# A change to a kernel

A Trainium2 kernel in Tile. Each change is traced through the code before it is run; then its result is given, and at the end why.

## The inputs

From the reference program:

~~~python
D_MODEL = 1024
BATCH = 1
SEQ = 256
DEPTH = 2
CTX_LEN = 256
GRID_W = 64
HEAD_DIM = 64
GROUP_WIDTH = D_MODEL // 4
QB = 128
ROPE_THETA = 10000.0
EPS = 1e-6
NEG = -1e30
F32 = jnp.float32
A_HEADS = GROUP_WIDTH // HEAD_DIM
A_QK = HEAD_DIM // 2
A_V = HEAD_DIM
B_HEADS = GROUP_WIDTH // HEAD_DIM
B_KV_HEADS = B_HEADS // 2
C_HEADS = GROUP_WIDTH // HEAD_DIM
C_Q_RANK = (3 * D_MODEL) // 16
C_KV_RANK = D_MODEL // 8
C_NOPE = HEAD_DIM
C_ROPE = HEAD_DIM // 2
C_V = HEAD_DIM
D_HEADS = GROUP_WIDTH // HEAD_DIM
D_KV_HEADS = D_HEADS // 2
WINDOW = 128
N_EXPERTS = 16
N_EXPERT_GROUPS = 4
EXPERTS_PER_GROUP = N_EXPERTS // N_EXPERT_GROUPS
TOP_K = 2
D_EXPERT = D_MODEL // 4
ALPHA = (2 * DEPTH) ** 0.25
BETA = (8 * DEPTH) ** -0.25
IN_COLS = sum(IN_SPLITS)
kernel_name = 'hybrid_parallel_head_groups_dit_moe'
~~~

The reference program's inputs, by name, type and shape:

~~~text
x: float32 [1, 256, 1024]
c: float32 [1, 1024]
ctx: float32 [1, 256, 1024]
c_ctx: float32 [1024]
w_ada: float32 [2, 1024, 6144]
b_ada: float32 [2, 6144]
w_in: float32 [2, 1024, 2144]
w_out: float32 [2, 1024, 1024]
diff_lambda_q1: float32 [2, 32]
diff_lambda_k1: float32 [2, 32]
diff_lambda_q2: float32 [2, 32]
diff_lambda_k2: float32 [2, 32]
diff_subln_g: float32 [2, 64]
gqa_q_norm_g: float32 [2, 64]
gqa_k_norm_g: float32 [2, 64]
mla_q_norm_g: float32 [2, 192]
mla_kv_norm_g: float32 [2, 128]
mla_w_uq: float32 [2, 192, 384]
mla_w_ukv: float32 [2, 128, 512]
swa_sink: float32 [2, 4]
ln1_g: float32 [2, 1024]
ln1_b: float32 [2, 1024]
ln2_g: float32 [2, 1024]
ln2_b: float32 [2, 1024]
router_w: float32 [1024, 16]
router_bias: float32 [16]
exp_w_gate: float32 [2, 16, 1024, 256]
exp_w_up: float32 [2, 16, 1024, 256]
exp_w_down: float32 [2, 16, 256, 1024]
~~~

## The kernel

This version passes the check below. Parts that the changes do not touch are left out, as marked.

~~~python
import math
from contextlib import ExitStack, contextmanager, nullcontext
import numpy as np
import concourse.bass as bass
import concourse.tile as tile
from concourse import mybir
from concourse.masks import make_identity
F32 = mybir.dt.float32
F32R = mybir.dt.float32r
BF16 = mybir.dt.bfloat16
I32 = mybir.dt.int32
AF = mybir.ActivationFunctionType
OP = mybir.AluOpType
AX = mybir.AxisListType
PSUM = bass.MemoryType.PSUM
DRAM = bass.MemoryType.DRAM
P = 128
D = 1024
KT = D // P
DEPTH = 2
SEQ = 256
CTX = 256
GRID_W = 64
THETA = 10000.0
EPS = 1e-6
ALPHA = (2 * DEPTH) ** 0.25
BIG = 1e30
NG = 4
EPG = 4
DE = 256
XW = D + EPG
CTX_TILES, LAT_TILES = (0, 1), (2, 3)
A_SC, B_SC, C_SC, D_SC = 32 ** -0.5, 64 ** -0.5, 96 ** -0.5, 64 ** -0.5
def _rope_table(rot):
    n = rot // 4
    inv = np.float32(THETA) ** (-np.arange(n, dtype=np.float32) / np.float32(n))
    t = np.arange(SEQ)
    ar = (t // GRID_W).astype(np.float32)[:, None] * inv
    ac = (t % GRID_W).astype(np.float32)[:, None] * inv
    cos = np.concatenate([np.cos(ar), np.cos(ar), np.cos(ac), np.cos(ac)], 1)
    sin = np.concatenate([np.sin(ar), np.sin(ac)], 1)
    both = np.concatenate([cos, -sin, sin], 1).astype(np.float32)
    return both.reshape(2, P, 2 * rot).transpose(1, 0, 2)
def shape_constants():
    rope = np.concatenate([_rope_table(32), _rope_table(64)], 2)
    k = np.arange(P)
    w0 = np.where(k[None, :] <= k[:, None], 0.0, -BIG)
    w1 = np.where(k[None, :] >= k[:, None], 0.0, -BIG)
    win = np.stack([w0, w1], 1).astype(np.float32)
    rows = np.zeros((P, 8), np.float32)
    for j in range(4):
        rows[32 * j:32 * j + 32, j] = A_SC
    for j in range(2):
        rows[64 * j:64 * j + 64, 4 + j] = B_SC
    blk = np.zeros((P, P), np.float32)
    blk[:64, :64] = 1.0 / 64
    blk[64:, 64:] = 1.0 / 64
    before = (k[:, None] < k[None, :]).astype(np.float32)
    small = np.zeros((P, 64), np.float32)
    small[:, 0:4] = 4 - np.arange(4)
    small[:, 4:8] = np.arange(4)
    g = np.arange(4)
    small[:, 8:24] = (g[None, :] < g[:, None]).astype(np.float32).reshape(-1)
    small[:, 24:28] = 512 * g
    small[:, 32:36] = 128 * g
    small[:, 28:32] = np.array([0, 256, 384, 512])
    return {
        "k_rope": np.ascontiguousarray(rope.reshape(P, -1)),
        "k_iota": k[None, :].astype(np.float32),
        "k_mat": np.ascontiguousarray(np.concatenate([blk, rows, small, win.reshape(P, -1), before], 1)),
    }
IN, INP, ON, ONP = 2,0,1,1
class Bag:
    def __init__(self, **k):
        self.__dict__.update(k)
class Rows:
    def __init__(self, n, x, s, cols):
        self.n, self.x, self.s, self.cols = n, x, s, cols
class Net:
    def __init__(self, ctx, tc, I, out, dbg=None):
        self.tc, self.nc, self.I, self.out = tc, tc.nc, I, out
        self.dbg = dbg or {}
        pool = lambda name, bufs, **k: ctx.enter_context(tc.tile_pool(name=name, bufs=bufs, **k))
        self.cp = pool("const", 1)
        self.small = pool("small", 4)
        self.up = pool("u", 11)
        self.rp = pool("raw", 4)
        self.hp = pool("h", 8)
        self.pp = pool("p", 6)
        self.pj = pool("pj", 3)
        self.ps = pool("ps", 1, space=PSUM)
        self.dr = pool("dr", 1, space=DRAM)
        self.flip = 0
        self.hold = None
        self.scatters = []
    def u(self, shape, dt, name):
        return self.up.tile(shape, dt, name=name, tag="u")
    def h(self, shape, name, dt=F32):
        return self.hp.tile(shape, dt, name=name, tag="h")
    def p(self, shape, name, dt=F32):
        return self.pp.tile(shape, dt, name=name, tag="p")
    def raw(self, shape, name):
        return self.rp.tile(shape, F32, name=name, tag="raw")
    def sm(self, shape, name, dt=F32, bufs=None):
        return self.small.tile(shape, dt, name=name, bufs=bufs)
    def pa(self, name):
        return self.ps.tile([P, 512], F32, name=name, tag="a", bufs=2)
    def pw(self, name):
        return self.ps.tile([P, 512], F32, name=name, tag="w", bufs=2)
    def pt(self, name):
        return self.ps.tile([P, 4, P], F32, name=name, tag="t", bufs=2)
    def po(self, name):
        return self.ps.tile([P, 512], F32, name=name, tag="o", bufs=2)
    def show(self, name, ap):
        if name in self.dbg:
            self.nc.sync.dma_start(self.dbg[name], ap)
    def copy(self, out, in_):
        self.flip ^= 1
        (self.nc.vector.tensor_copy if self.flip else self.nc.scalar.copy)(out, in_)
    def rstd(self, ss, n, scale, name):
        nc = self.nc
        v = self.sm([P, n], name + "v")
        nc.vector.tensor_scalar(v, ss, scale, EPS, op0=OP.mult, op1=OP.add)
        r = self.sm([P, n], name + "r")
        nc.gpsimd.tensor_tensor(r, v, self.mhalf[:, :n], OP.pow)
        return r
    def ln_rows(self, x):
        nc = self.nc
        st = self.sm([P, 2, 6], "bst")
        for h in range(2):
            nc.vector.bn_stats(st[:, h, :], x[:, h * 512:(h + 1) * 512])
        mv = self.sm([P, 2], "bmv")
        nc.vector.bn_aggr(mv, st)
        return mv[:, 0:1], self.rstd(mv[:, 1:2], 1, 1.0, "ln")
    def ln_norm(self, out, x):
        mean, r = self.ln_rows(x)
        self.nc.vector.tensor_scalar(out, x, mean, r, op0=OP.subtract, op1=OP.mult)
    def ln_sums(self, x, total):
        nc = self.nc
        m = self.sm([P, 2], "lnm")
        nc.vector.tensor_scalar(m[:, 0:1], total, -1.0 / D, None, op0=OP.mult)
        nc.vector.tensor_scalar(m[:, 1:2], total, 1.0 / D, None, op0=OP.mult)
        sq = self.pj.tile([P, D], BF16, name="lnsq", tag="pj")
        ss = self.sm([P, 1], "lnss")
        self.last_sq = nc.scalar.activation(sq, x, AF.Square, bias=m[:, 0:1], accum_out=ss)
        return m[:, 1:2], self.rstd(ss, 1, 1.0 / D, "ls")
    def affine(self, out, t, x, mean, r, g, b, total=None):
        stt = self.nc.vector.scalar_tensor_tensor
        stt(t, x, mean, g, op0=OP.subtract, op1=OP.mult)
        stt(out, t, r, b, op0=OP.mult, op1=OP.add, accum_out=total)
    def split_w(self, hi, lo, src, n, eng):
        m = src.shape[1]
        for a in range(0, m, n):
            s = slice(a, a + n)
            self.nc.scalar.copy(hi[:, s], src[:, s])
            (self.nc.gpsimd if eng(a) else self.nc.vector).tensor_sub(lo[:, s], src[:, s], hi[:, s].bitcast(F32))
    def split(self, hi, lo, src, after=None):
        if after is not None:
            with self.tc.issue_after(after.ins):
                self.nc.scalar.copy(hi, src)
        else:
            self.nc.scalar.copy(hi, src)
        self.nc.vector.tensor_sub(lo, src, hi.bitcast(F32))
    def mm3(self, out, a, b, start, stop):
        mm = self.nc.tensor.matmul
        mm(out, a[0], b[0], start=start, stop=False)
        mm(out, a[0], b[1], start=False, stop=False)
        return mm(out, a[1], b[0], start=False, stop=stop)
    @contextmanager
    def ordered(self, last=None):
        cur, tc = self.nc.cur_bb, self.tc
        last = {} if last is None else last
        n0 = len(cur.bb.instructions)
        yield
        assert self.nc.cur_bb is cur
        held = {getattr(self.nc, e).engine for e in ("tensor", "vector", "scalar", "gpsimd")}
        free = {d.ins.name for d in self.scatters}
        for i in cur.bb.instructions[n0:]:
            if i.engine in held:
                if i.engine in last:
                    tc.add_manual_dep(i, last[i.engine], mybir.DependencyInfo(
                        mybir.DependencyClass.NoSync, mybir.DependencyReason.DATA), reason="in the order written")
                if i.name not in free:
                    last[i.engine] = i.name
    def consts(self):
        nc, cp, I = self.nc, self.cp, self.I
        nc.scalar.preload_act_table_set("natural_log_exp_and_others")
        self.ident = cp.tile([P, P], F32, name="ident")
        make_identity(nc, self.ident)
        cin = self.pj.tile([16, P], F32, name="cin", tag="pj")
        nc.sync.dma_start(cin[0:8, :], I["c"].rearrange("b (t p) -> (b t) p", p=P))
        nc.sync.dma_start(cin[8:16, :], I["c_ctx"].rearrange("(t p) -> t p", p=P))
        self.mhalf = cp.tile([P, 8], F32, name="mhalf")
        nc.vector.memset(self.mhalf, -0.5)
        self.eps = cp.tile([P, 1], F32, name="eps")
        nc.vector.memset(self.eps, EPS)
        self.ones_r = cp.tile([P, P], F32, name="ones_r")
        nc.vector.memset(self.ones_r, 1.0 / P)
        self.ones_b = cp.tile([P, P], BF16, name="ones_b")
        nc.vector.memset(self.ones_b, 1.0)
        e = self.pj.tile([16, P], F32, name="cexp", tag="pj")
        nc.scalar.activation(e, cin, AF.Exp, scale=-1.0)
        nc.vector.tensor_scalar_add(e, e, 1.0)
        r = self.pj.tile([16, P], F32, name="crec", tag="pj")
        nc.vector.reciprocal(r, e)
        nc.vector.tensor_mul(cin, cin, r)
        pc = self.pt("pc")
        nc.tensor.transpose(pc[:, 0, :16], cin, self.ident[:16, :16])
        self.cst = cp.tile([P, KT, 32], F32, name="cst")
        for s in range(2):
            nc.vector.tensor_copy(self.cst[:, :, 16 * s:16 * s + 16],
                                  pc[:, 0, 8 * s:8 * s + 8, None].to_broadcast([P, KT, 16]))
    def consts2(self):
        nc, cp, I = self.nc, self.cp, self.I
        self.rope = cp.tile([P, 2, 192], F32, name="rope")
        nc.scalar.dma_start(self.rope.rearrange("p a b -> p (a b)"), I["k_rope"])
        m = cp.tile([P, P + 72], F32, name="kmat")
        nc.scalar.dma_start(m, I["k_mat"][:, 0:P + 72])
        self.blk = m[:, 0:P]
        self.rowsel = m[:, P:P + 8]
        self.kc = m[:, P + 8:P + 72]
        m = self.pj.tile([P, 3 * P], F32, name="kmat2", tag="pj")
        nc.scalar.dma_start(m, I["k_mat"][:, P + 72:4 * P + 72])
        self.win = cp.tile([P, 2, P], BF16, name="win")
        nc.gpsimd.tensor_copy(self.win.rearrange("p a b -> p (a b)"), m[:, 0:2 * P])
        self.before = cp.tile([P, P], BF16, name="before")
# ... lines 227 to 237 left out
    def ada_load(self, l, i, ks, al=None):
        nc, I = self.nc, self.I
        ts = []
        for k in ks:
            t = al([P, 4, 512], F32, "adaw") if al else self.raw([P, 4, 512], "adaw")
            nc.sync.dma_start(t.rearrange("p j n -> p (j n)"),
                              I["w_ada"][l, k * P:(k + 1) * P, i * 2048:(i + 1) * 2048])
            ts.append(t)
# ... lines 246 to 257 left out
    def ada_lead(self, l, h, mod):
        nc, I = self.nc, self.I
        acc = []
        def unit(u):
            if not acc:
                acc.append(self.po("adaacc"))
            t = self.raw([P, 2, 2, 512], "adaw")
# ... lines 265 to 276 left out
    def ada_lead_end(self, l, h, acc, mod):
# ... lines 278 to 291 left out
        k = slice(4 * h, 4 * h + 4)
# ... lines 293 to 302 left out
    def ada_units(self, l, i):
        acc = []
        def unit(k):
            if not acc:
                acc.append(self.po("adaacc"))
# ... lines 308 to 311 left out
    def ada_split(self, l, i):
        k0, acc, ts = KT // 2, [], []
        def unit(k):
            if not acc:
                acc.append(self.po("adaacc"))
# ... lines 317 to 323 left out
        def run():
            acc.append(self.po("adaacc"))
# ... lines 326 to 340 left out
        src = self.adaD[l, s, i, 2 * half:2 * half + 2].rearrange("(o j) n -> o (j n)", o=1)
# ... lines 342 to 353 left out
        n = src.free_size()
        nk = n // 256
        for j in range(nk):
            nc.vector.tensor_scalar(t[:, j * 256:(j + 1) * 256], src[:, j * 256:(j + 1) * 256],
                                    mod[:, 1, k + j, st:st + 1], mod[:, 0, k + j, st:st + 1], op0=OP.mult, op1=OP.add)
        h, lw = (xT[a][k // 4][:, k % 4:k % 4 + nk, c0:c0 + 256] for a in range(2))
        t3 = t[:, :n].rearrange("p (a b) -> p a b", a=nk)
        nc.scalar.copy(h, t3)
        (nc.vector if (k // 2) % 2 else nc.gpsimd).tensor_sub(lw, t3, h.bitcast(F32))
    def norm_T(self, x, tiles, dst):
        nc = self.nc
        xn = [self.p([P, D], "xn") for _ in tiles]
        for n, i in enumerate(tiles):
            self.ln_norm(xn[n], x[i])
        for k in range(0, KT, 2):
            ps = self.pt("xT")
            for j in range(4):
                nc.tensor.transpose(ps[:, j, :], xn[j % 2][:, (k + j // 2) * P:(k + j // 2 + 1) * P], self.ident)
            dst(k, ps.rearrange("p a b -> p (a b)"))
    def unit_rows(self, out, x, mean, r):
        nc = self.nc
        nb = self.sm([P, 1], "nb")
        nc.vector.tensor_scalar(nb, mean, r, -1.0, op0=OP.mult, op1=OP.mult)
        nc.scalar.activation(out, x, AF.Identity, scale=r, bias=nb)
    def next_norm(self, x, total):
        mean, r = self.ln_sums(x, total)
        xn = self.p([P, D], "xn")
        self.unit_rows(xn, x, mean, r)
        return xn
    def next_xT(self, xT, xn, i, mod):
        nc = self.nc
        s = 0 if i in LAT_TILES else 1
        c = slice(i * P, (i + 1) * P)
        for h in range(2):
            ps = self.pt("xT")
            t = self.pj.tile([P, 4, P], F32, name="xm", tag="pj")
            for k in range(4):
                kk = 4 * h + k
                nc.tensor.transpose(ps[:, k, :], xn[:, kk * P:(kk + 1) * P], self.ident)
            for k in range(4):
                kk = 4 * h + k
                a, b = mod[:, 1, kk, s:s + 1], mod[:, 0, kk, s:s + 1]
                if k % 2:
                    nc.scalar.activation(t[:, k, :], ps[:, k, :], AF.Identity, scale=a, bias=b)
                else:
                    nc.vector.tensor_scalar(t[:, k, :], ps[:, k, :], a, b, op0=OP.mult, op1=OP.add)
            nc.scalar.copy(xT[0][h][:, :, c], t)
            (nc.vector if h else nc.gpsimd).tensor_sub(xT[1][h][:, :, c], t, xT[0][h][:, :, c].bitcast(F32))
    def hold_xT(self, xs, tiles):
        held = [self.h([P, 4, 256], "xnT") for _ in range(2)]
        self.norm_T(xs, tiles, lambda k, ps: self.copy(
            held[k // 4][:, k % 4:k % 4 + 2, :].rearrange("p a b -> p (a b)"), ps))
        return held
    def release_xT(self, xT, held, mod, h):
        for k in range(4 * h, 4 * h + 4, 2):
            for st, tiles in ((1, CTX_TILES), (0, LAT_TILES)):
                self.xT_out(xT, k, tiles[0] * P, held[st][k // 4][:, k % 4:k % 4 + 2, :].rearrange("p a b -> p (a b)"), mod, st)
    def w_half(self, l, segs, h, wide=False):
        W = self.I["w_in"][l]
        width = sum(n for _, n in segs)
        t = self.raw([P, 4, width], "wraw")
        o = 0
        for c0, n in segs:
            d = self.nc.sync.dma_start(t[:, :, o:o + n],
                                   W[h * 512:(h + 1) * 512, c0:c0 + n].rearrange("(t p) n -> p t n", p=P))
            o += n
# ... lines 420 to 435 stand in the diff
    def project(self, xT, W, tiles, width, post, alone=False):
        units = []
        for n, i in enumerate(tiles):
            units += self.project_units(xT, W, i, width, post, self.pa if alone and n % 2 else self.pw)
        self.fill(units, len(units))
    def project_units(self, xT, W, i, width, post, al):
        out = []
        def unit(h):
            if h == 0:
                out.append(al("pw"))
            self.project_half(out[0], xT, [w[2 * h:2 * h + 2] for w in W], i, width, h)
            if h == 1:
                post(i, out[0])
        return [lambda h=h: unit(h) for h in range(2)]
    def project_half(self, out, xT, W, i, width, h):
        for k in range(4):
            self.mm3(out[:, :width], (xT[0][h][:, k, i * P:(i + 1) * P], xT[1][h][:, k, i * P:(i + 1) * P]),
                     [w[k // 2][:, k % 2, :] for w in W], h == 0 and k == 0, h == 1 and k == 3)
    def project_T(self, out, xT, W, c0, t0, n, h):
        if h == 0:
            out.append(self.pw("pwT"))
        for k in range(4):
            self.mm3(out[0][:, :n], [w[2 * h + k // 2][:, k % 2, c0:c0 + P] for w in W],
                     (xT[0][h][:, k, t0:t0 + n], xT[1][h][:, k, t0:t0 + n]),
                     h == 0 and k == 0, h == 1 and k == 3)
    def do_rope(self, out, src, n, rot, lat, swap=False):
        nc = self.nc
        o = 0 if rot == 32 else 64
        tab = self.rope[:, lat, o:o + 2 * rot]
        hf = rot // 4
        cos = tab[:, None, 0:rot].to_broadcast([P, n, rot])
        a = self.pj.tile([P, 256], F32, name="ropa", tag="pja", bufs=2)
        a = a[:, :n * rot].rearrange("p (v h x f) -> p v h x f", v=n, h=2, x=2)
        s5 = src.rearrange("p v (h x f) -> p v h x f", h=2, x=2)
        for x in range(2):
            sn = tab[:, rot + x * rot // 2:rot + (x + 1) * rot // 2].rearrange("p (h f) -> p h f", h=2)
            nc.vector.tensor_mul(a[:, :, :, x, :], s5[:, :, :, 1 - x, :], sn[:, None].to_broadcast([P, n, 2, hf]))
        m = self.pj.tile([P, 256], F32, name="ropm", tag="pjm", bufs=1)
        m = m[:, :n * rot].rearrange("p (v r) -> p v r", v=n)
        nc.vector.tensor_mul(m, src, cos)
        a = a.rearrange("p v h x f -> p v (h x f)")
        if swap:
            out, m, a = self.swapped(out), self.by2(m), self.by2(a)
        nc.vector.tensor_add(out, m, a)
    @staticmethod
    def swapped(t):
        return t.rearrange("p (j s) d -> p s j d", s=2)
    @staticmethod
    def by2(t):
        return t.rearrange("p (s j) d -> p s j d", s=2)
    def head_norm(self, src, n, g, out=None):
        nc = self.nc
        sq = self.pj.tile([P, 256], F32, name="hsq", tag="pja", bufs=2)
        sq = sq[:, :n * 64].rearrange("p (v d) -> p v d", v=n)
        nc.scalar.activation(sq, src, AF.Square)
        ss = self.sm([P, 4], "hss")
        nc.vector.tensor_reduce(ss[:, :n], sq, axis=AX.X, op=OP.add)
        r = self.rstd(ss[:, :n], n, 1.0 / 64, "hn")
        t = self.pj.tile([P, 256], F32, name="hnt", tag="pjb", bufs=2)
        t = t[:, :n * 64].rearrange("p (v d) -> p v d", v=n)
        nc.vector.tensor_mul(t, src, r[:, :n, None].to_broadcast([P, n, 64]))
        gb = g[:, None, :].to_broadcast([P, n, 64])
        if out is None:
            nc.gpsimd.tensor_mul(t, t, gb)
        else:
            nc.gpsimd.tensor_mul(self.swapped(out), self.by2(t), self.by2(gb))
        return t
    def qs(self, i):
        return slice((i - self.q0) * P, (i - self.q0 + 1) * P)
# ... lines 505 to 530 left out
        src = ps[:, 0:256].rearrange("p (v d) -> p v d", v=8)
# ... lines 532 to 540 left out
    def post_BDkv(self, i, ps):
# ... lines 542 to 558 left out
        sl = slice(i * P, (i + 1) * P)
# ... lines 560 to 572 left out
        src = ps[:, 0:256].rearrange("p (v d) -> p v d", v=8)
# ... lines 574 to 596 left out
        src = ps[:, 0:256].rearrange("p (v d) -> p v d", v=4)
# ... lines 598 to 675 left out
        nc, I, cp = self.nc, self.I, self.cp
# ... lines 677 to 710 left out
        self.wukv = cp.tile([P, 512], F32, name="wukv")
        nc.scalar.dma_start(self.wukv, I["mla_w_ukv"][l])
    def front(self, l, xT, first, fill):
# ... lines 714 to 730 left out
        W = {}
        def load(n, segs):
            W[n] = self.w_chunk(l, segs)
        def units(n, tiles, width, post):
            return [f for i in tiles for f in self.project_units(xT, W[n], i, width, post, self.pw)]
        def mix(a, n):
            out, b = [], [fill.pop(0) for _ in range(min(n, len(fill)))]
            while a or b:
                if a and (not b or len(a) >= len(b)):
                    out.append(a.pop(0))
                else:
                    out.append(b.pop(0))
# ... lines 743 to 754 left out
        def work_D():
            kv = [lambda h=h: self.project_T(pc, xT, W["c"], 0, 0, 512, h) for h in range(2)]
            kv.append(lambda: self.post_ckv(pc[0]))
            if l == 0:
                return take(4)+kv+take(4)+wo
            kr = [lambda h=h: self.project_T(pr, xT, W["c"], 32, 0, 256, h) for h in range(2)]
            kr.append(lambda: self.post_krT(pr[0]))
# ... lines 762 to 783 left out
    def probs(self, t):
# ... lines 785 to 790 left out
        t.P = self.p([P, 2, 512], "P")
        t.nm = nm = self.sm([P, 2], "nm")
        S = []
        for j in range(2):
            s, nk = self.scores(*qk(j), i, kind == "D")
            S.append(s)
# ... lines 797 to 835 left out
    def values(self, g):
# ... lines 837 to 840 left out
        if not g.o:
            g.o.append(self.po("oT"))
# ... lines 843 to 856 left out
        oT, src = self.oT[g.kind], g.o[0][:, :n]
# ... lines 858 to 861 left out
            t = self.pj.tile([P, 512], F32, name="on", tag="pj")
# ... lines 863 to 869 left out
            self.nsink = self.sm([P, 4], "nsink")
            self.nc.vector.tensor_scalar_mul(self.nsink, self.sink, -1.0)
        n = self.nq
        if n == 512:
            self.oT[kind] = self.u([P, 2, 2, n], F32R, "oT")
        elif kind in "AD":
            t = self.u([P, 2, 2, 2, n], F32R, "oT")
            self.oT[kind] = t[:, 0]
            self.oT["B" if kind == "A" else "C"] = t[:, 1]
    def attend(self, l, phases):
        steps = []
        for kind, work, before in phases:
            new = []
            for p in range(2):
                o = []
                for tiles in self.groups:
                    g = Bag(kind=kind, p=p, tiles=tiles, PT={}, o=o)
                    new += [Bag(kind=kind, p=p, group=g, i=i, js=js, start=None)
                            for i in tiles for js in ([(0,), (1,)] if kind == "A" else [(0, 1)])]
            new[0].start = lambda kind=kind, before=before: self.attend_start(kind, before)
            for n, t in enumerate(new):
                t.work, t.left = work, max(len(new) - n - 0, 1)
            steps += new
        due, last, jobs = {}, {}, []
        at = lambda n, f, *a: due.setdefault(n, []).append(lambda: f(*a))
        for n in range(len(steps) + 5):
            t, b = (steps[m] if 0 <= m < len(steps) else None for m in (n, n - 1))
            if t and t.start:
                t.start()
                jobs = t.work()
            with self.ordered(last):
                if t:
                    self.probs(t)
                for f in due.pop(n, []):
                    f()
                if b:
                    self.turn(b)
                    g = b.group
                    if b.i == g.tiles[-1] and 1 in b.js:
                        at(n + 1, self.values, g)
                        if g.tiles is self.groups[-1]:
                            m = n + 2
                            if g.kind == "A":
                                at(m, self.head_square, g)
                            at(m + (g.kind == "A"), self.head_out, g)
                if t:
                    self.normalise(t)
            if t:
                self.fill(jobs, -(-len(jobs) // t.left))
    def residual(self, x, y, gate, out, mul=None, sums=False):
        nc = self.nc
        mul = mul or nc.vector.tensor_mul
        tot = self.sm([P, 4], "restot", bufs=8) if sums else None
        for h in range(2):
            s = slice(h * 512, (h + 1) * 512)
            t = self.pj.tile([P, 512], F32, name="rest", tag="pj")
            mul(t, y[h], gate[:, s])
            nc.vector.scalar_tensor_tensor(out[:, s], x[:, s], ALPHA, t, op0=OP.mult, op1=OP.add,
                                           **({"accum_out": tot[:, h:h + 1]} if sums else {}))
        if sums:
            nc.vector.tensor_tensor(tot[:, 2:3], tot[:, 0:1], tot[:, 1:2], OP.add)
            return tot, self.ln_sums(out, tot[:, 2:3])
    def load_w_out(self, l):
        self.W = W = [[None] * 2 for _ in range(2)]
        for n in range(2):
            for h in range(2):
# ... lines 936 to 951 stand in the diff
        streams = (0, 1) if T == 4 else (0,)
        self.g1 = self.bc_ada(l, 1, 0, streams)
        self.ln = self.bc_pair("ln1_g", "ln1_b", l)
        if T == 4:
            self.sh2 = self.bc_ada(l, 1, 1, streams, self.raw)
            self.sc2 = self.bc_ada(l, 2, 0, streams, self.raw)
        else:
            t = self.u([P, 2, D], F32, "shsc")
            self.sh2, self.sc2 = self.bc_row(t[:, 0:1], l, 0, 1, 1), self.bc_row(t[:, 1:2], l, 0, 2, 0)
        self.ready = []
        self.route_start(T)
        if T == 4:
            ahead, run, rest = self.ada_late
            ahead()
        toks = [Rows(n, xs[i], 0 if i in LAT_TILES else 1, self.qs(i)) for n, i in enumerate(tiles)]
        end = toks[-1]
        with self.ordered():
            for n, k in enumerate(toks):
                p = toks[n - 1] if n else None
                self.out_half(k, W, 0, "AB")
                if n:
                    self.rows_turn(p)
                    self.rows_affine(p, 0)
                    self.rows_scale(p)
                    if n > 1:
                        self.route_gate(toks[n - 2])
                    self.rows_affine(p, 1)
                    self.rows_sums(p, 3)
                    if n == 3:
                        self.route_choose(0)
                    if n == T - 1:
                        self.rows_scale(p)
                self.out_half(k, W, 0, "CD")
                self.rows_residual(k, 0)
                if n:
                    if n < T - 1:
                        self.rows_scale(p)
                    self.rows_modulate(p, n < T - 1)
                    if n == 3:
                        self.weave(self.route_weights(0))
                self.out_half(k, W, 1)
                if n and k is not end:
                    self.rows_logits(p)
                self.rows_residual(k, 1)
                if k is not end:
                    self.rows_sums(k, 2)
            p = toks[-2]
            self.rows_stats(end)
            self.rows_scaled(p)
            self.rows_logits(p)
            if T == 4:
                self.route_count(0)
            self.rows_turn(end)
            if T == 4:
                self.weave(self.route_slot(0))
                self.route_send(0)
            self.rows_logits(end)
            self.rows_affine(end, 0)
            self.route_gate(p)
            self.rows_affine(end, 1)
            self.rows_stats(end, True)
            self.rows_shifted(p)
            self.rows_modulate(end)
            self.route_gate(end)
            n0 = T - 2
            self.route_choose(n0)
# ... lines 1018 to 1028 left out
        if T == 2:
            self.ready.append(self.expert_weights(l, 0, late=True))
    def out_half(self, k, W, c, kinds="ABCD"):
        if kinds[0] == "A":
            k.y = (self.pa if c else self.pw)("pwo")
        for kind in kinds:
            m = "ABCD".index(kind)
            for p in range(2):
                a = [self.oT[kind][:, p, q, k.cols] for q in range(2)]
                self.mm3(k.y, a, W[c][m // 2][2 * (m % 2) + p], m == 0 and p == 0, m == 3 and p == 1)
    def rows_residual(self, k, c):
        s = slice(c * 512, c * 512 + 512)
# ... lines 1041 to 1069 left out
    def rows_scale(self, k):
        k.r.append(self.rstd(k.ss, 1, 1.0 / D, "ls"))
    def rows_affine(self, k, c):
        stt = self.nc.vector.scalar_tensor_tensor
        if c == 0:
            k.h = (self.h if k.n == 3 else self.raw if k.n == 2 else self.p)([P, XW], "hx")
# ... lines 1076 to 1082 left out
    def rows_modulate(self, k, full=True):
        nc = self.nc
        self.hx.append(k.h)
# ... lines 1086 to 1093 left out
    def rows_turn(self, k):
        k.yT = []
        for q in range(2):
# ... lines 1097 to 1101 left out
            k.yT.append(yT)
# ... lines 1103 to 1111 left out
        nc, I, T = self.nc, self.I, len(self.qt)
# ... lines 1113 to 1118 left out
        at = {}
# ... lines 1120 to 1173 left out
        self.scatters, self.hx, self.slots = [], [], {}
# ... lines 1175 to 1195 left out
    def route_choose(self, n0):
        nc, kc, ar = self.nc, self.kc, self.ar
        tt, ts, red = nc.vector.tensor_tensor, nc.vector.tensor_scalar, self.red
        two = slice(n0, n0 + 2)
# ... lines 1200 to 1252 left out
    def route_slot(self, n0):
        nc, kc, ar = self.nc, self.kc, self.ar
        tt = nc.vector.tensor_tensor
        two, pc = slice(n0, n0 + 2), self.pc
        val, slot, pick = self.val[:, two, :], ar(2), ar(2, 4)
        self.slots[n0] = slot
# ... lines 1259 to 1262 left out
    def route_send(self, n0):
        for q in range(2):
# ... lines 1265 to 1269 left out
            self.scatters.append(d)
# ... lines 1271 to 1317 left out
        stt(nx, over, float(P), nx, op0=OP.is_gt, op1=OP.add)
# ... lines 1319 to 1321 left out
        stt(xbase, xb, float(P), cap, op0=OP.mult, op1=OP.subtract)
        nc.vector.tensor_scalar_add(xbase, xbase, float(nb * P))
        tt(dlt, base, xbase, OP.subtract)
        bT = lambda a: a[:, None, :].to_broadcast([P, T, 4])
        val, pre, slot = ar(T, 4), ar(T, 4), ar(T)
        tt(pre, self.val, bT(kc[:, 24:28]), OP.subtract)
        tt(val, pre, bT(cap), OP.is_lt)
        tt(val, val, bT(dlt), OP.mult)
        tt(val, val, bT(xbase), OP.add)
        tt(val, val, pre, OP.add)
        tt(val, val, self.ogb, OP.mult)
        self.red(slot, val, OP.add)
        self.yslot = self.small.tile([P, 4], I32, name="yslot", bufs=1)
        nc.vector.tensor_copy(self.yslot[:, :T], slot)
        x1, row, m5 = ar(4), ar(4), ar(5)
        self.red(m5[:, 0:1], nx, OP.add)
        for x in range(2):
            tt(x1, xb, nx, OP.add)
            ts(x1, x1, float(x), None, op0=OP.is_gt)
            stt(x1, xb, float(x), x1, op0=OP.is_le, op1=OP.mult)
            stt(row, xb, -float(P), cap, op0=OP.mult, op1=OP.add)
            stt(row, row, float(x * P), kc[:, 24:28], op0=OP.add, op1=OP.add)
            stt(row, row, 1.0, x1, op0=OP.mult, op1=OP.mult, accum_out=m5[:, 3 + x:4 + x])
            stt(x1, x1, 1.0, iota4, op0=OP.mult, op1=OP.mult, accum_out=m5[:, 1 + x:2 + x])
        nc.vector.tensor_copy(self.metai[:, 8:13], m5)
    def block_in(self, row0, al, eng=None):
        nc = self.nc
        xb = al([P, XW], "xb")
        (eng or nc.scalar).dma_start(xb, self.X[row0:row0 + P, :] if isinstance(row0, int) else self.X[bass.ds(row0, P), :])
        hl = self.u([P, 2, KT, P], F32R, "xbhl")
        hi, lo = hl[:, 0], hl[:, 1]
        for q in range(2):
            pt = self.pt("xbp")
            for k in range(4):
                nc.tensor.transpose(pt[:, k, :], xb[:, (4 * q + k) * P:(4 * q + k + 1) * P], self.ident)
            self.split(hi[:, 4 * q:4 * q + 4, :], lo[:, 4 * q:4 * q + 4, :], pt)
        gt = self.sm([P, 4], "gt", bufs=8)
        nc.gpsimd.tensor_copy(gt, xb[:, D:XW])
        return hi, lo, gt
    def block_pick(self):
        nc = self.nc
        oh = [self.ar(P) for _ in range(2)]
        for n in range(2):
            self.picked = nc.vector.tensor_scalar(oh[n], self.iota, self.slots[0][:, n:n + 1], None, op0=OP.is_equal)
        hl = self.u([P, 2, KT, P], F32R, "xbhl")
        hi, lo = hl[:, 0], hl[:, 1]
        for q in range(2):
            pt = self.pt("xbp")
            for k in range(4):
                for n in range(2):
                    nc.tensor.matmul(pt[:, k, :], self.hx[n][:, (4 * q + k) * P:(4 * q + k + 1) * P], oh[n],
                                     start=(n == 0), stop=(n == 1))
            self.split(hi[:, 4 * q:4 * q + 4, :], lo[:, 4 * q:4 * q + 4, :], pt)
        pg = self.pa("gtp")
        for n in range(2):
            nc.tensor.matmul(pg[:, :4], oh[n], self.hx[n][:, D:XW], start=(n == 0), stop=(n == 1))
        gt = self.sm([P, 4], "gt", bufs=8)
        nc.vector.tensor_copy(gt, pg[:, :4])
        return hi, lo, gt
    def weight(self, t, w, e, *idx):
        self.nc.sync.dma_start(t, w[(e, *idx)] if isinstance(e, int) else
                               w[(bass.ds(e, 1), *idx)].rearrange("o p t n -> (o p) t n"))
    def split2(self, hi, lo, src, cut, after):
        with self.tc.issue_after(after.ins) if after else nullcontext():
            self.nc.scalar.copy(hi, src)
        n = src.shape[1]
        for eng, a, b in ((self.nc.vector, 0, cut), (self.nc.gpsimd, cut, n)):
# ... lines 1389 to 1397 stand in the diff
        I, W, Wd = self.I, [], []
        if rare:
            gu = [x[l].rearrange("e (h t p) n -> e h p t n", p=P, t=2) for x in (I["exp_w_gate"], I["exp_w_up"])]
            for h in range(4):
                t = self.h([P, 2, 512], "egu")
                for c in range(2):
                    self.weight(t[:, :, 256 * c:256 * c + 256], gu[c], e, h)
                W += self.quarter(t, "egu", 2, None)
            dn = I["exp_w_down"][l].rearrange("e (t p) (c n) -> e t p c n", p=P, c=2)
            for f in range(2):
                t = self.h([P, 2, 512], "edn")
                self.weight(t, dn, e, f)
                Wd += self.quarter(t, "edn", 2, None)
            return W, Wd
        for h in range(2):
            W += self.weights_in(l, e, h, after)
            if h == 0 and between:
                between()
        t = self.raw([P, 2, D], "edn")
        self.weight(t, I["exp_w_down"][l].rearrange("e (t p) n -> e p t n", p=P), e)
        t = t.rearrange("p f (c n) -> p (f c) n", c=2)
# ... lines 1419 to 1430 stand in the diff
        ys = [[self.po("y0"), self.po("y1")] if b == 0 else [self.pw("y2"), self.pw("y3")] for b in range(len(yrows))]
        for j in range(EPG):
            W, Wd = ready.pop(0) if ready else self.expert_weights(l, grp * EPG + j, after if j < 2 else None, rare)
            if j == 2 and ahead:
                ahead()
            for b, (hi, lo, gt) in enumerate(blocks):
                ps = self.pa("pgu")
                for h in range(2):
                    for k in range(4):
                        kk = 4 * h + k
                        self.mm3(ps, (hi[:, kk, :], lo[:, kk, :]), W[kk], kk == 0, kk == KT - 1)
                th = self.pj.tile([P, 256], F32, name="th", tag="pja", bufs=2)
                self.tanh_x = nc.scalar.activation(th, ps[:, 0:256], AF.Tanh, scale=0.5)
                ac = self.pj.tile([P, 256], F32, name="ac", tag="pjb", bufs=2)
                nc.vector.scalar_tensor_tensor(ac, th, 1.0, ps[:, 0:256], op0=OP.add, op1=OP.mult)
                nc.vector.scalar_tensor_tensor(ac, ac, gt[:, j:j + 1], ps[:, 256:512], op0=OP.mult, op1=OP.mult)
                pt = self.pt("acp")
                for f in range(2):
                    nc.tensor.transpose(pt[:, f, :], ac[:, f * P:(f + 1) * P], self.ident)
                ah = self.pj.tile([P, 2, P], F32R, name="ah", tag="pjd", bufs=2)
                alo = self.pj.tile([P, 2, P], F32R, name="alo", tag="pjl", bufs=1)
                self.split(ah, alo, pt[:, 0:2, :])
                for n in range(2):
                    for f in range(2):
                        self.mm3(ys[b][n], (ah[:, f, :], alo[:, f, :]),
                                 Wd[2 * f + n],
                                 j == 0 and f == 0, j == EPG - 1 and f == 1)
        for b, r in enumerate(yrows):
            yo = al([P, D], "yo")
            for n in range(2):
                self.copy(yo[:, n * 512:(n + 1) * 512], ys[b][n])
            nc.scalar.dma_start(self.Y[r:r + P, :], yo)
    def moe(self, l, xs, tiles, mod):
        nc, tc = self.nc, self.tc
        T = len(tiles)
        ET = mybir.EngineType
        load = lambda c, hi, **k: nc.values_load(self.metai[0:1, c:c + 1], min_val=0, max_val=hi,
                                                 skip_runtime_bounds_check_because="worked out on the chip", **k)
        top = 16 * P - P
        streams = (0, 1) if T == 4 else (0,)
        if T == 4:
            grp = [load(r, 3, engines=[ET.SP]) for r in range(NG)]
            base = [load(4 + r, 12 * P, engines=[ET.Activation if r else ET.SP]) for r in range(NG)]
            xrows = [[b, b + P] if r == 0 else [b] for r, b in enumerate(base)]
        else:
            grp = range(NG)
            xrows = [[4 * P * g] for g in grp]
        row = 0
        blocks = []
        enter = lambda: blocks.append(self.blocks_in(xrows[0], eng=nc.sync if T == 4 else None))
        if T == 4:
            self.ready.append(self.expert_weights(l, grp[0] * EPG, between=enter))
        else:
            blocks.append([self.block_pick()])
            W, dn = self.ready[0]
            self.ready[0] = W, dn(self.picked)
        for r in range(NG):
            ahead = (lambda: blocks.append(self.blocks_in(xrows[r + 1]))) if r < NG - 1 else None
            rows = [row + P * c for c in range(len(xrows[r]))]
            self.experts(l, grp[r], blocks[r], rows, self.last_tanh if T == 4 else self.picked, ahead=ahead, ready=self.ready)
            row = rows[-1] + P
            if r == 0:
                self.route_slots()
        g2 = self.bc_ada(l, 2, 1, streams)
        ln = self.bc_pair("ln2_g", "ln2_b", l)
        if mod is not None:
# ... lines 1497 to 1509 left out
        for n, i in enumerate(tiles):
# ... lines 1511 to 1514 left out
            ygs.append(yg)
# ... lines 1516 to 1541 left out
    def load_x(self, tiles, after=None):
        xs = {}
        with self.tc.issue_after(after.ins) if after else nullcontext():
# ... lines 1545 to 1561 left out
        held = {1: self.hold_xT(xs, CTX_TILES), 0: self.hold_xT(xs, LAT_TILES)}
# ... lines 1563 to 1598 left out
    def zero_fill(self):
        nc = self.nc
        z = self.raw([P, XW], "zero")
# ... lines 1602 to 1610 left out
def body(tc, I, out, dbg=None):
    with ExitStack() as ctx:
        Net(ctx, tc, I, out, dbg).run()
def kernel(**inputs):
# ... lines 1615 to 1619 left out
    I = {k[3:-5]: nc.dram_tensor(k, a.shape, mybir.dt.from_np(a.dtype), kind="ExternalInput").ap()
# ... lines 1621 to 1626 left out
~~~

## The check

Each version is built for the chip and then run in the instruction-level simulator with its race detector on. The run must end, and the outputs must be finite and agree with the reference within bounds. A version can fail by a data race, a semaphore race, a deadlock, NaN or inf, wrong values, a read of memory that it has not written, or a refusal by the build. The simulator fills memory that was never written with NaN and refuses most reads of bytes that still belong to an earlier tile. Tile gives a tile its slot at its first write; tiles of one tag take their slots in the order in which the code first writes them, while other ready work may be reordered; a deadlock over slots is found when the kernel is built. The race detector takes semaphore waits and drains, with what follows from them, as order. Queue order serves between TensorE's matmuls and transposes, except in the row-tile case below; on another engine it does not order a compute instruction's write after an earlier compute instruction's read, whatever the distance. It also counts as data races, when nothing orders them, two engines on one PSUM bank and 32-partition quadrant, reads included; two matmuls from different row tiles of one tiling mode into one bank and quadrant; and two Pool instructions in which different Q7 cores both read or both write the same 16 partitions, the cores being counted from each operand's start partition. A wait on an engine's compute instruction covers its earlier compute instructions. Most reads of SBUF or PSUM bytes last written under another tensor's name are refused, padding included.

## Change 1, to the kernel above

~~~diff
--- before.py
+++ after.py
@@ -420,16 +420,16 @@
             if self.hold:
                 self.wait_for(d, self.hold)
         self.hold = None
-        his, los = [], []
+        lo = t.bitcast(F32R)
         if wide:
-            hl = [self.u([P, 4, width], F32R, n) for n in ("whi", "wlo")]
-            self.split2(hl[0], hl[1], t, 3, None)
-            return [[a[:, 0:2], a[:, 2:4]] for a in hl]
+            hi = self.u([P, 4, width], F32R, "whi")
+            self.split2(hi, lo, t, 3, None)
+            return [[a[:, 0:2], a[:, 2:4]] for a in (hi, lo)]
+        his = []
         for q in range(2):
             his.append(self.h([P, 2, width], "whi", F32R))
-            los.append(self.h([P, 2, width], "wlo", F32R))
-            self.split_w(his[-1], los[-1], t[:, 2 * q:2 * q + 2, :], IN, lambda a: INP)
-        return his, los
+            self.split_w(his[-1], lo[:, 2 * q:2 * q + 2, :], t[:, 2 * q:2 * q + 2, :], IN, lambda a: INP)
+        return his, [lo[:, 0:2], lo[:, 2:4]]
     def w_chunk(self, l, segs, wide=False):
         a, b = self.w_half(l, segs, 0, wide), self.w_half(l, segs, 1, wide)
         return a[0] + b[0], a[1] + b[1]
@@ -936,16 +936,17 @@
                 t = self.raw([P, 4, 512], "woraw")
                 self.nc.sync.dma_start(t, self.I["w_out"][l, h * 512:(h + 1) * 512, n * 512:(n + 1) * 512]
                                        .rearrange("(t p) n -> p t n", p=P))
+                lo = t.bitcast(F32R)
                 if n == 0:
-                    hl = [self.u([P, 4, 512], F32R, m) for m in ("wohi", "wolo")]
-                    self.split_w(hl[0], hl[1], t, ON, lambda a: ONP)
-                    W[n][h] = [[a[:, k, :] for a in hl] for k in range(4)]
+                    hi = self.u([P, 4, 512], F32R, "wohi")
+                    self.split_w(hi, lo, t, ON, lambda a: ONP)
+                    W[n][h] = [[a[:, k, :] for a in (hi, lo)] for k in range(4)]
                 else:
                     W[n][h] = []
                     for q in range(2):
-                        hl = [self.h([P, 2, 512], m, F32R) for m in ("wohi", "wolo")]
-                        self.split_w(hl[0], hl[1], t[:, 2 * q:2 * q + 2, :], ON, lambda a: ONP)
-                        W[n][h] += [[a[:, k, :] for a in hl] for k in range(2)]
+                        hi, s = self.h([P, 2, 512], "wohi", F32R), slice(2 * q, 2 * q + 2)
+                        self.split_w(hi, lo[:, s], t[:, s], ON, lambda a: ONP)
+                        W[n][h] += [[a[:, k, :] for a in (hi, lo[:, s])] for k in range(2)]
     def out_proj(self, l, xs, tiles):
         nc, W = self.nc, self.W
         T = len(tiles)
@@ -1389,9 +1390,9 @@
             if b > a:
                 eng.tensor_sub(lo[:, a:b], src[:, a:b], hi[:, a:b].bitcast(F32))
     def quarter(self, t, name, cut, after):
-        hl = [self.h([P, 2, 512], name + m, F32R) for m in "hl"]
-        self.split2(hl[0], hl[1], t, cut, after)
-        return [[a[:, k, :] for a in hl] for k in range(2)]
+        hi, lo = self.h([P, 2, 512], name, F32R), t.bitcast(F32R)
+        self.split2(hi, lo, t, cut, after)
+        return [[a[:, k, :] for a in (hi, lo)] for k in range(2)]
     def blocks_in(self, xrows, rare=False, eng=None):
         return [self.block_in(r, self.h if rare else self.p, eng) for r in xrows]
     def expert_weights(self, l, e, after=None, rare=False, between=None, late=False):
@@ -1419,12 +1420,12 @@
         down = lambda after: self.quarter(t[:, 0:2], "edn", 2, after) + self.quarter(t[:, 2:4], "edn", 1, after)
         return W, down if late else down(after)
     def weights_in(self, l, e, h, after):
-        t = self.raw([P, 4, 512], "egu")
+        t = (self.u([P, 4, 512], F32, "egu") if h and False else self.raw([P, 4, 512], "egu"))
         for c, n in enumerate(("exp_w_gate", "exp_w_up")):
             self.weight(t[:, :, 256 * c:256 * c + 256], self.I[n][l].rearrange("e (h t p) n -> e h p t n", p=P, t=4), e, h)
-        hl = [self.u([P, 4, 512], F32R, m) for m in ("eguh", "egul")]
-        self.split2(hl[0], hl[1], t, 3, after)
-        return [[a[:, k, :] for a in hl] for k in range(4)]
+        hi, lo = self.u([P, 4, 512], F32R, "eguh"), t.bitcast(F32R)
+        self.split2(hi, lo, t, 3, after)
+        return [[a[:, k, :] for a in (hi, lo)] for k in range(4)]
     def experts(self, l, grp, blocks, yrows, after=None, rare=False, ahead=None, ready=()):
         nc = self.nc
         al = self.h if rare else self.p
~~~

### Trace

1. The diff, hunk by hunk.
- `w_half`: the `wlo` tiles (tags "u" and "h") are removed. `lo = t.bitcast(F32R)` is the loaded tile `wraw` of tag "raw" (pool `raw`, 4 slots).
- `load_w_out`: the `wolo` tiles are removed. `lo` is `woraw` itself, tag "raw", four tiles per call.
- `quarter`: `lo` becomes the source `t`, which is `edn` of tag "raw", or an "h" tile when `rare`.
- `weights_in`: `h and False` always selects `self.raw`. `egul` is removed and `lo` is the raw `egu` tile.
- No PSUM bank, explicit semaphore, shape or index changes.

2. Do the in-place values survive? In `split2`, `scalar.copy(hi, src)` reads the whole source, then `tensor_sub(lo[:, a:b], src[:, a:b], hi[:, a:b].bitcast(F32))` overwrites slice a:b. The subtraction reads `hi`, so it waits for the copy to complete, and that wait also orders its write after the copy's read. With `cut = 3` VectorE takes 0:3 and GpSimd 3:4, which are disjoint. Output and first input are the same elements at the same addresses. In `split_w` the order per slice is the same: `IN = 2` gives one slice 0:2, `ON = 1` gives slices of one row. In `expert_weights`, `down` splits `t[:, 0:2]` and `t[:, 2:4]` once each, so no slice is subtracted twice. The values equal those before.

3. Names and operands. `bitcast` is a view of the same tile, so `lo` is written and read under the name `wraw`, `woraw`, `egu` or `edn`. Each slice is first written by the DMA, then by the subtraction, before any `mm3` reads it. All operands stay in SBUF, legal for GpSimd and TensorE. One new thing: bytes read by a matmul as F32R now have an F32 DMA among their writers; the last writer has an F32R output. On whether the build objects to that, the Trainium skill does not say; nothing is concluded from it.

4. Lifetimes. Before, a raw tile named `wraw`, `woraw`, `egu` or `edn` was freed once copy and subtraction ended, with no TensorE reader. Now its last reader is `mm(out, a[0], b[1], ...)` in `mm3`. Tag "raw" has 4 slots and its tiles are first written in code order, so every new raw tile needs one of four older ones to be finished. Tags "u" and "h" lose tiles, so their pressure falls and no space grows.

5. `w_half` and `front`. `w_chunk` takes two raw tiles, held until the last projection that uses `W[n]`. Two loaded chunks fill all four slots. The order of the `load` calls is in lines left out, so no count is formed here.

6. `load_w_out`. The loops n = 0, 1 and h = 0, 1 write four `woraw` tiles: A0 (n=0,h=0), A1 (0,1), A2 (1,0), A3 (1,1). These are all four slots. `out_half(k, W, c)` reads `W[c][m // 2]`, so A0 serves `out_half(k, W, 0, "AB")`, A1 serves "CD", A2 and A3 serve `out_half(k, W, 1)`. Every token tile k reads all four. The earliest release is A0, after `out_half(toks[-1], W, 0, "AB")`. The call site is left out, but it precedes `out_proj`, which reads `self.W`.

7. Raw tiles in `out_proj` with T == 4. `self.sh2 = self.bc_ada(l, 1, 1, streams, self.raw)` and `self.sc2 = self.bc_ada(l, 2, 0, streams, self.raw)` pass the raw allocator, so at least two more raw tiles follow A0..A3. The body of `bc_ada` is left out. `rows_affine` with c == 0 has `self.raw if k.n == 2`, so `hx` of token 2 is a raw tile too, behind `sh2` and `sc2` in code order. `ahead()` may add more; its body is left out.

8. The loop under `with self.ordered():`, which chains the instructions of TensorE, VectorE, ScalarE and GpSimd in written order.
- n = 0: out_half AB, CD, `rows_residual(k0, 0)`, `out_half(k0, W, 1)`, `rows_residual(k0, 1)`. No raw slot is released, since tokens 1 to 3 still read A0..A3.
- n = 1: `rows_modulate(toks[0], True)` comes before `rows_residual(k1, 1)` and `rows_logits(toks[0])`. The lines that read `sh2` and `sc2` are left out. If any step for token 0 or 1 reads them on VectorE, ScalarE or GpSimd, it waits for a raw slot, hence for token 3's matmuls on A0. Those sit on TensorE behind `rows_turn` and `rows_logits` of tokens 0 and 1 and behind PSUM tags "w" and "a" with `bufs=2`, which later VectorE instructions must drain. That would be a cycle, but it rests on unseen readers.

9. A cycle from the printed allocation lines, at n = 3. The order is `out_half(k3, W, 0, "AB")`, `rows_turn(k2)`, `rows_affine(k2, 0)`, ..., `out_half(k3, W, 0, "CD")`, `rows_residual(k3, 0)`, `out_half(k3, W, 1)`. After the AB half, A0 is free: one slot. `sh2` is first in line and takes it. `sc2` needs a second slot and `hx` of token 2 a third. A1 is freed after the CD half, A2 and A3 only within `out_half(k3, W, 1)`. So `hx` of token 2 needs A2, or the release of `sh2` or `sc2`; `rows_modulate(end)` and `rows_shifted(p)` stand after the loop, later than the writer of `hx`.

10. Can TensorE reach `out_half(k3, W, 1)` without VectorE passing the write of `hx`? Tag "w": k3's c = 0 tile needs k1's slot, drained at n = 1. Tag "a": k3's c = 1 tile needs k1's slot, likewise drained, unless left-out steps take "a" tiles in between. Besides the CD half, the printed TensorE work between is `rows_turn(k2)`, written before `rows_affine`. So step 9 alone does not close a cycle; TensorE might run ahead here. This corrects its opening claim. What remains certain from printed lines is that `sh2` and `sc2` cannot be written before token 3's AB and CD halves.

11. Can tokens 0 and 1 finish without them? `route_gate(toks[n - 2])` runs at n = 2 for token 0, `route_choose(0)` at n = 3 before `out_half(k3, W, 0, "CD")`, and `route_weights(0)` at n = 3 before `out_half(k3, W, 1)`. `rows_modulate(p, True)` runs at n = 1 and n = 2, and appends `k.h` to `self.hx`, the modulated expert input. A modulation at n = 1 has the shift and scale rows as its only printed candidates. Then `rows_residual(k1, 1)` and `rows_residual(k2, 0)` queue behind it or depend on the same chain, and k3's AB half follows `out_half(k2, W, 1)` and `rows_logits(k1)` on TensorE. The cycle of step 8 closes on that reading.

12. Experts. One expert now holds three raw tiles (`egu` twice, `edn`). In `experts`, the `egu` pair is freed after the `pgu` matmuls and `edn` after the `ys` matmuls, before expert j+1 is read, so the loop advances with one spare slot. In the last layer with T == 2, `expert_weights(l, 0, late=True)` comes after all `out_half` calls, whose matmuls free the slots. `between=enter` uses tag "p". This part loses overlap without a cycle.

13. Weighing. Values, names and ordering of the in-place writes hold (steps 2, 3). The four `woraw` tiles occupy all of tag "raw" until the last token tile, while `sh2`, `sc2` and `hx` must be written for earlier tokens in an ordered block. That slot cycle does not depend on schedule and is found at build. `front` may show a similar one earlier, of the same kind. A refusal over F32R is unsupported and ranks below. The forecast is a deadlock over raw slots.

Verdict before the run: it deadlocks (chance of passing: 4 in 100).

### Result

The version deadlocked.

~~~text
DeadlockException: Deadlock detected!
Tile adaw_2628 (needed by I-2629, InstDMACopy from kernel.py::243) is waiting for a slot of tag 'raw' of pool 'raw' (bufs=4); all of that tag's slots are held by woraw_2553, woraw_2564, woraw_2575, woraw_2587.
Tile wukv_6158 (needed by I-6159, InstDMACopy from kernel.py::712) is waiting for a slot of tag 'wukv' (without tag= or offset=, a tile's tag is its name) of pool 'const' (bufs=1); all of that tag's slots are held by rprep_2673.
If the tiles on a line above must be live at the same time, raise bufs= for their tag or give some of them another tag.
  line 1624, in kernel: with tile.TileContext(nc) as tc:
~~~

## Trying a fix

Steps 6 and 13 found it: woraw_2553, 2564, 2575 and 2587 hold all four raw slots. The waiter is adaw_2628, loaded in `ada_load`, rather than `sh2`; wukv_6158 behind rprep_2673 is likely a consequence. `load_w_out` must leave tag "raw"; loading into the former `wolo` slots stays in place.

~~~diff
--- before.py
+++ after.py
@@ -934,10 +934,9 @@
         for n in range(2):
             for h in range(2):
-                t = self.raw([P, 4, 512], "woraw")
-                self.nc.sync.dma_start(t, self.I["w_out"][l, h * 512:(h + 1) * 512, n * 512:(n + 1) * 512]
-                                       .rearrange("(t p) n -> p t n", p=P))
-                lo = t.bitcast(F32R)
+                src = self.I["w_out"][l, h * 512:(h + 1) * 512, n * 512:(n + 1) * 512].rearrange("(t p) n -> p t n", p=P)
                 if n == 0:
-                    hi = self.u([P, 4, 512], F32R, "wohi")
+                    t = self.u([P, 4, 512], F32, "woraw")
+                    self.nc.sync.dma_start(t, src)
+                    hi, lo = self.u([P, 4, 512], F32R, "wohi"), t.bitcast(F32R)
                     self.split_w(hi, lo, t, ON, lambda a: ONP)
                     W[n][h] = [[a[:, k, :] for a in (hi, lo)] for k in range(4)]
@@ -945,7 +944,9 @@
                     W[n][h] = []
                     for q in range(2):
-                        hi, s = self.h([P, 2, 512], "wohi", F32R), slice(2 * q, 2 * q + 2)
-                        self.split_w(hi, lo[:, s], t[:, s], ON, lambda a: ONP)
-                        W[n][h] += [[a[:, k, :] for a in (hi, lo[:, s])] for k in range(2)]
+                        t = self.h([P, 2, 512], "woraw")
+                        self.nc.sync.dma_start(t, src[:, 2 * q:2 * q + 2, :])
+                        hi, lo = self.h([P, 2, 512], "wohi", F32R), t.bitcast(F32R)
+                        self.split_w(hi, lo, t, ON, lambda a: ONP)
+                        W[n][h] += [[a[:, k, :] for a in (hi, lo)] for k in range(2)]
     def out_proj(self, l, xs, tiles):
         nc, W = self.nc, self.W
~~~

The output weights now take four "u" and eight "h" tiles, the counts and sizes of the passing kernel, and no raw slot, so the ada loads can proceed. Pool space is unchanged. Layer 0's earlier projection chunks evidently released enough raw slots for `woraw` to be written. Layer 1's `front` and the expert weights, which still hold raw tiles longer, may hide a second slot cycle, since their order is partly left out. Chance of passing: 72 in 100.

The patched version was refused by the build.

~~~text
DOES NOT COMPILE: [INTERNAL_ERROR] [NCC_INLA001] Unhandled exception with message: === BIR verification failed ===
Reason: Instruction output is consumed by FP32r matmult I-301 but is not rounded to FP32r
Instruction: I-293
Opcode: DMACopy
Instruction Source: (DMACopy: I-293)Source Kernel "kernel:"File "kernel.py",line 417
Output index: 0
Argument AP:
Access Pattern: [[2048,128],[512,4],[1,512]]
Offset: 0
Memory Location: {wraw_292}@SB<0,123552>(128x8192)#Internal DebugInfo: <wraw_292||[128, 4, 512]>
[cut]
~~~

### A second try, on top of the first

The slot deadlock no longer shows; the build now reports a fault that it hid. The verifier refuses I-293, the DMA at line 417 that loads wraw_292, because FP32r matmul I-301 consumes that memory and the DMA's output is not rounded to FP32r. `lo = t.bitcast(F32R)` in `w_half` makes loaded memory such an operand; the later rounded subtraction does not excuse the first writer. `load_w_out`, `quarter` and `weights_in` carry the same slip. By the Trainium skill's page on DMA, a float32r destination casts and needs the GpSimd queue, and rounding at the load would lose the low part. A repair must keep the in-place low part out of FP32r matmuls: leave it F32, and let `mm3` read both operands of that product as F32.

~~~diff
--- before.py
+++ after.py
@@ -163,5 +163,8 @@
         self.nc.vector.tensor_sub(lo, src, hi.bitcast(F32))
     def mm3(self, out, a, b, start, stop):
-        mm = self.nc.tensor.matmul
+        def mm(out, x, y, **k):
+            if F32 in (x.dtype, y.dtype):
+                x, y = x.bitcast(F32), y.bitcast(F32)
+            return self.nc.tensor.matmul(out, x, y, **k)
         mm(out, a[0], b[0], start=start, stop=False)
         mm(out, a[0], b[1], start=False, stop=False)
@@ -421,5 +424,5 @@
                 self.wait_for(d, self.hold)
         self.hold = None
-        lo = t.bitcast(F32R)
+        lo = t
         if wide:
             hi = self.u([P, 4, width], F32R, "whi")
@@ -938,5 +941,5 @@
                     t = self.u([P, 4, 512], F32, "woraw")
                     self.nc.sync.dma_start(t, src)
-                    hi, lo = self.u([P, 4, 512], F32R, "wohi"), t.bitcast(F32R)
+                    hi, lo = self.u([P, 4, 512], F32R, "wohi"), t
                     self.split_w(hi, lo, t, ON, lambda a: ONP)
                     W[n][h] = [[a[:, k, :] for a in (hi, lo)] for k in range(4)]
@@ -946,5 +949,5 @@
                         t = self.h([P, 2, 512], "woraw")
                         self.nc.sync.dma_start(t, src[:, 2 * q:2 * q + 2, :])
-                        hi, lo = self.h([P, 2, 512], "wohi", F32R), t.bitcast(F32R)
+                        hi, lo = self.h([P, 2, 512], "wohi", F32R), t
                         self.split_w(hi, lo, t, ON, lambda a: ONP)
                         W[n][h] += [[a[:, k, :] for a in (hi, lo)] for k in range(2)]
@@ -1392,5 +1395,5 @@
                 eng.tensor_sub(lo[:, a:b], src[:, a:b], hi[:, a:b].bitcast(F32))
     def quarter(self, t, name, cut, after):
-        hi, lo = self.h([P, 2, 512], name, F32R), t.bitcast(F32R)
+        hi, lo = self.h([P, 2, 512], name, F32R), t
         self.split2(hi, lo, t, cut, after)
         return [[a[:, k, :] for a in (hi, lo)] for k in range(2)]
@@ -1425,5 +1428,5 @@
         for c, n in enumerate(("exp_w_gate", "exp_w_up")):
             self.weight(t[:, :, 256 * c:256 * c + 256], self.I[n][l].rearrange("e (h t p) n -> e h p t n", p=P, t=4), e, h)
-        hi, lo = self.u([P, 4, 512], F32R, "eguh"), t.bitcast(F32R)
+        hi, lo = self.u([P, 4, 512], F32R, "eguh"), t
         self.split2(hi, lo, t, 3, after)
         return [[a[:, k, :] for a in (hi, lo)] for k in range(4)]
~~~

The loaded tiles are now read only by F32 matmuls, so no FP32r matmul consumes a DMA's output, while every high part is still written as F32R. The low parts lose no precision. The new risks are F32 and F32R matmuls in one accumulation group, an F32 view of a high part, and a left-out user of these weights that bypasses `mm3`. The first patch showed no deadlock, which favours a pass. Chance of passing: 70 in 100.

The patched version passed the check.

The run confirms that leaving tag "raw" and keeping the low parts F32 clear both build faults; the version was not run on a chip. It cures them, but gives up FP32r for the product with the low part and the raw staging of the output weights. For the output weights the change's saving of "u" and "h" tiles is gone too; it remains for the projection and expert weights. "read only by F32 matmuls" is false: copy and subtraction read them too. The wukv remark in the first try guessed at left-out lines. No hunk was tested alone.

## Why change 1 failed

Two rules decide the case. Tile frees a slot only after its tile's last access, which for these `woraw` tiles is a read. Before the change the last readers of `woraw` were the copy and `tensor_sub` in `split_w`, so its slots returned without waiting for any `out_half` matmul. The message does not print the edge from the waiting load back to the holders, and the callers of `ada_load` are left out. Likely the `out_half` matmuls wait on work that needs `adaw`.

The second rule is the verifier's, as the message puts it: the output of an instruction, here a DMA from a kernel input, that an FP32r matmul consumes must be rounded to FP32r. Separate `wlo`, `wolo`, `egul` and `edn` low tiles kept that rule, since only `tensor_sub` wrote them, with an F32R output. A view of the loaded tile does not, because the F32 DMA is among its writers.

On a chip. The build stops while the instructions are being ordered, so no program exists and nothing reaches a chip.

The trace in hindsight. The holders were right and the waiter was wrong. Step 6 decided the first fault.

Step 9 is false in "`sh2` is first in line and takes it": the message shows an `adaw` tile waiting ahead of it. The places that step 9 gives `sc2` and `hx` fall with it, and step 10 had already withdrawn its opening claim of a cycle. Steps 8, 11 and 13 built the cycle on left-out readers of `sh2` and `sc2`; the message does not show that cycle. Step 7 left `ahead()` open and never counted `ada_load`, whose raw allocation is printed.

Step 3 saw the F32 DMA among the writers of an F32R operand but drew nothing from it, and step 13 ranked a refusal low. The second run settles it: the build refuses exactly that. The deadlock had hidden it, because the build stopped earlier.

Step 4 names `a[0], b[1]` as the last read; in `project_T` the weights are the `a` operands, so there it is `a[1], b[0]`.

The patched version still reads `wraw`, `egu` and `edn` in matmuls and passes, so the similar cycle that step 13 feared in `front` did not appear, and the claim of step 12 that the expert loop has no cycle holds.

To carry over. When a change reuses a staging tile in place as a matmul operand, move its release to the last matmul that reads it and count the live tiles of that tag against `bufs`. List every allocator of the tag that runs before that matmul, including prefetch helpers such as `ada_load`. Then check the dtype of every writer of the tile: a plain F32 DMA from a kernel input, such as these weight loads, rules it out as an FP32r operand, even when a later instruction rewrites the same bytes rounded.
